# A change to a kernel

A Trainium2 kernel in Tile for eight cores. Each change is traced through the code before it is run; then its result is given, and at the end why.

## The inputs

From the reference program:

~~~python
D_MODEL = 1024
BATCH = 1
SEQ = 512
DEPTH = 2
GRID_W = 64
CTX_LEN = 256
EPS = 1e-6
CONV_DIM = 512
CONV_K = 31
MLSTM_HEADS = 4
MLSTM_DIM = 1024
MLSTM_HEAD_DIM = MLSTM_DIM // MLSTM_HEADS
MLSTM_CHUNK = 64
M_INIT = -1e30
ATTN_HEADS = 8
ATTN_KV_HEADS = 2
ATTN_GROUP = ATTN_HEADS // ATTN_KV_HEADS
ATTN_HEAD_DIM = 64
ATTN_DIM = ATTN_HEADS * ATTN_HEAD_DIM
KV_DIM = ATTN_KV_HEADS * ATTN_HEAD_DIM
Q_BLOCK = 128
ROPE_THETA = 10000.0
D_FF = 2816
FFN_CONV_K = 3
N_BRANCH = 3
IN_SIZES = (2 * CONV_DIM, 3 * MLSTM_DIM, MLSTM_DIM, 4 * MLSTM_HEADS, ATTN_DIM, KV_DIM, KV_DIM, N_BRANCH * D_MODEL)
N_IN = sum(IN_SIZES)
kernel_name = "hybrid_conv_mlstm_gqa_prefix_dit_block"
_drawn_inputs = setup_float32
def setup_float32(seed: int = 0) -> dict:
    key = jax.random.key(0)
    ks = jax.random.split(key, 32)
    f32 = jnp.float32
    D = D_MODEL
    L = DEPTH
    def nrm(i, shape, scale):
        return jax.random.normal(ks[i], shape, f32) * scale
    fb = jnp.linspace(3.0, 6.0, MLSTM_HEADS, dtype=f32)
    zh = jnp.zeros((MLSTM_HEADS,), f32)
    gate_base = jnp.concatenate([zh, fb, zh, fb])
    return {
        "x": nrm(0, (BATCH, SEQ, D), 1.0),
        "c": nrm(1, (BATCH, D), 1.0),
        "ctx": nrm(2, (BATCH, CTX_LEN, D), 1.0),
        "c_ctx": nrm(3, (D,), 1.0),
        "ada_w": nrm(4, (L, D, 6 * D), 0.5 * D ** -0.5),
        "ada_b": nrm(5, (L, 6 * D), 0.02),
        "norm1_w": 1.0 + nrm(6, (L, D), 0.02),
        "norm2_w": 1.0 + nrm(7, (L, D), 0.02),
        "w_in": nrm(8, (L, D, N_IN), D ** -0.5),
        "branch_gate_b": nrm(9, (L, N_BRANCH * D), 0.02),
        "conv_dw_w": nrm(10, (L, CONV_K, CONV_DIM), CONV_K ** -0.5),
        "conv_dw_b": nrm(11, (L, CONV_DIM), 0.02),
        "conv_ln_w": 1.0 + nrm(12, (L, CONV_DIM), 0.02),
        "conv_ln_b": nrm(13, (L, CONV_DIM), 0.02),
        "w_conv_out": nrm(14, (L, CONV_DIM, D), CONV_DIM ** -0.5),
        "mlstm_gate_b": gate_base + nrm(15, (L, 4 * MLSTM_HEADS), 0.1),
        "mlstm_norm_w": 1.0 + nrm(16, (L, MLSTM_DIM), 0.02),
        "w_mlstm_out": nrm(17, (L, MLSTM_DIM, D), MLSTM_DIM ** -0.5),
        "q_norm_w": 1.0 + nrm(18, (L, ATTN_HEAD_DIM), 0.02),
        "k_norm_w": 1.0 + nrm(19, (L, ATTN_HEAD_DIM), 0.02),
        "w_attn_out": nrm(20, (L, ATTN_DIM, D), ATTN_DIM ** -0.5),
        "w_out": nrm(21, (L, D, D), D ** -0.5),
        "ffn_w_up": nrm(22, (L, D, 2 * D_FF), D ** -0.5),
        "ffn_conv_w": nrm(23, (L, FFN_CONV_K, 2 * D_FF), FFN_CONV_K ** -0.5),
        "ffn_conv_b": nrm(24, (L, 2 * D_FF), 0.02),
        "ffn_w_down": nrm(25, (L, D_FF, D), D_FF ** -0.5),
    }
def setup_float32(seed=0):
    import zlib
    import numpy as np
    out = dict(_drawn_inputs(seed))
    spreads = {}
    factors = {'norm1_w': 7.08,
     'norm2_w': 6.32,
     'branch_gate_b': 8.0,
     'conv_dw_b': 8.0,
     'conv_ln_w': 8.0,
     'conv_ln_b': 8.0,
     'mlstm_norm_w': 8.0,
     'q_norm_w': 8.0,
     'k_norm_w': 8.0,
     'ffn_conv_b': 6.809}
    for name, (base, spread) in spreads.items():
        noise = np.random.default_rng([zlib.crc32(name.encode()), seed]).standard_normal(out[name].shape)
        drawn = base * np.exp(spread * noise) if base else spread * noise
        out[name] = jnp.asarray(drawn.astype(out[name].dtype))
    for name, factor in factors.items():
        out[name] = (out[name] * factor).astype(out[name].dtype)
    return out
def setup_inputs():
    return {k: jnp.asarray(v).astype(jnp.bfloat16) for k, v in setup_float32(0).items()}
~~~

## The kernel

This version passes the check below.

~~~python
import numpy as np
import ml_dtypes
import concourse.bass as bass
from concourse import mybir
BF = mybir.dt.bfloat16
H = mybir.dt.float16
F32 = mybir.dt.float32
ACTF = mybir.ActivationFunctionType
ALU = mybir.AluOpType
AXX = mybir.AxisListType.X
RG = [list(range(8))]
ALL8 = ("core_a", "core_b", "hbm")
EPS = 1e-6
P = 128
BIG = 1e30
A_N1, A_N2, A_ADAB, A_C, A_CC = 0, 8, 16, 22, 30
NA = 38
R_BGB, R_LNW, R_LNB, R_CDB, R_QK, R_FW, R_FB, R_DW, R_MN = 0, 3, 7, 11, 12, 13, 31, 37, 68
NB = 69
C_Q, C_K, C_V, C_AV, C_G, C_AQ, C_AK, C_CA, C_CG, C_MO, C_BG = (
    0, 256, 512, 640, 704, 720, 784, 848, 912, 976, 1104)
NWI = 1488
def input_shard_spec():
    return {
        "x": (None, ALL8, None),
        "ctx": (None, ALL8, None),
        "ada_w": (None, None, ALL8),
        "ada_b": (None, ALL8),
        "conv_dw_w": (None, None, ALL8),
        "conv_dw_b": (None, ALL8),
    }
def _constants():
    i = np.arange(P)
    ident = np.eye(P, dtype=np.float32)
    tri_f = (i[:, None] <= i[None, :]).astype(np.float32)
    tri_b = (i[:, None] >= i[None, :]).astype(np.float32)
    msk_f = np.where(tri_f > 0, 0.0, BIG).astype(np.float32)
    msk_b = np.where(tri_b > 0, 0.0, BIG).astype(np.float32)
    row = np.repeat(np.arange(8, dtype=np.float32), 64)
    col = np.tile(np.arange(64, dtype=np.float32), 8)
    inv = (10000.0 ** (-np.arange(16, dtype=np.float32) / 16)).astype(np.float32)
    ang = np.concatenate([row[:, None] * inv, col[:, None] * inv], axis=-1)
    cos = np.tile(np.cos(ang).T, (4, 1)).astype(np.float32)
    sin = np.tile(np.sin(ang).T, (4, 1)).astype(np.float32)
    f32 = np.concatenate([ident, tri_f, tri_b, msk_f, msk_b], axis=1)
    cs16 = np.concatenate([cos, sin], axis=1).astype(np.float16)
    bf = ml_dtypes.bfloat16
    eye2 = (i[:, None] % 64 == np.arange(64)[None, :]).astype(np.float32)
    rot = np.zeros((P, P), np.float32)
    for m in range(P):
        b, j = m // 64 * 64, m % 64
        if j < 32:
            rot[b + j + 32, m] = -1.0
        else:
            rot[b + j - 32, m] = 1.0
    bones = (i[:, None] // 64 == i[None, :] // 64).astype(np.float32)
    ones = np.ones((P, P), np.float32)
    b16 = np.concatenate([ident, eye2, rot, bones, ones], axis=1).astype(bf)
    sel = np.zeros((8, P, 4), np.float32)
    for c in range(8):
        sel[c, :, c // 2] = 1.0
    return f32, b16, sel, cs16
def kernel(tc, ins, outs):
    nc = tc.nc
    V, S, G, T, SP = nc.vector, nc.scalar, nc.gpsimd, nc.tensor, nc.sync
    pid = SP.partition_id()
    f32c, b16c, selc, cs16c = _constants()
    d_f32 = nc.inline_tensor(f32c, name="cst_f32")
    d_b16 = nc.inline_tensor(b16c, name="cst_b16")
    d_sel = nc.inline_tensor(selc.reshape(8 * P, 4), name="cst_sel")
    d_cs = nc.inline_tensor(cs16c, name="cst_cs")
    import contextlib
    es = contextlib.ExitStack()
    with es:
        es.enter_context(nc.allow_low_precision(reason="16-bit stages feeding 16-bit matmuls"))
        cp = es.enter_context(tc.sbuf_pool(name="const", bufs=1))
        wp = es.enter_context(tc.sbuf_pool(name="weights", bufs=1))
        ap_ = es.enter_context(tc.sbuf_pool(name="acts", bufs=1))
        rp = es.enter_context(tc.sbuf_pool(name="rot", bufs=2))
        psA = es.enter_context(tc.psum_pool(name="psA", bufs=4))
        psB = es.enter_context(tc.psum_pool(name="psB", bufs=4))
        def pa(name="pa"):
            return psA.tile([P, 512], F32, name=name, tag="A")
        def pb(name="pb"):
            return psB.tile([P, 512], F32, name=name, tag="B")
        def bcast(ap, axis, n):
            a = ap.unsqueeze(axis)
            shp = list(a.shape)
            shp[axis] = n
            return a.broadcast_to(shp)
        def v8(ap, n):
            return ap.rearrange("p (r t) -> p r t", t=n)
        def set_log():
            S.preload_act_table_set("natural_log_exp_and_others")
        def set_silu():
            S.preload_act_table_set("silu_and_others")
        def after(first, then):
            tc.add_manual_dep(first.ins, then.ins.name,
                              mybir.DependencyInfo(mybir.DependencyClass.Sync, mybir.DependencyReason.DATA),
                              reason="keep weight loads out of the exchange")
        wa, va, vb, wi, wg16, wca, wml, wo, wu, wd = {}, {}, {}, {}, {}, {}, {}, {}, {}, {}
        def load_ada(l):
            wa[l] = wp.tile([P, 8, 768], BF, name=f"wa{l}", tag=f"X{l}")
            SP.dma_start(out=wa[l][:], in_=ins["ada_w"][l].rearrange("(k p) n -> p k n", p=P))
        def load_va(l, q):
            t = cp.tile([NA, P], BF, name=f"va{l}")
            va[l] = t
            for r, n, src in ([(A_C, 8, ins["c"][0]), (A_CC, 8, ins["c_ctx"])] if l == 0 else []) + [
                    (A_ADAB, 6, ins["ada_b"][l]), (A_N1, 8, ins["norm1_w"][l]), (A_N2, 8, ins["norm2_w"][l])]:
                q.dma_start(out=t[r:r + n, :], in_=src.rearrange("(r n) -> r n", n=P))
        def load_vb(l):
            t = vb[l]
            def ld(r, n, src, w=P):
                SP.dma_start(out=t[r:r + n, 0:w], in_=src)
            ld(R_CDB, 1, ins["conv_dw_b"][l:l + 1, :], 64)
            ld(R_DW, 31, ins["conv_dw_w"][l], 64)
            ld(R_BGB, 3, ins["branch_gate_b"][l].rearrange("(r n) -> r n", r=3)[:, bass.ds(pid * P, P)])
            ld(R_MN, 1, ins["mlstm_norm_w"][l:l + 1, bass.ds(pid * P, P)])
            SP.dma_start(out=t[R_QK:R_QK + 1, 0:64], in_=ins["q_norm_w"][l:l + 1, :])
            SP.dma_start(out=t[R_QK:R_QK + 1, 64:128], in_=ins["k_norm_w"][l:l + 1, :])
            ld(R_LNW, 4, ins["conv_ln_w"][l].rearrange("(r n) -> r n", n=P))
            ld(R_LNB, 4, ins["conv_ln_b"][l].rearrange("(r n) -> r n", n=P))
            for h in range(2):
                for b in range(3):
                    w = P if b < 2 else 96
                    o = h * 2816 + b * P
                    ld(R_FW + (h * 3 + b) * 3, 3, ins["ffn_conv_w"][l][:, bass.ds(pid * 352 + o, w)], w)
                o = h * 2816
                ld(R_FB + h * 3, 2, ins["ffn_conv_b"][l][bass.ds(pid * 352 + o, 256)].rearrange("(r n) -> r n", n=P))
                ld(R_FB + h * 3 + 2, 1, ins["ffn_conv_b"][l:l + 1, bass.ds(pid * 352 + o + 256, 96)], 96)
        def load_win(l):
            t = wp.tile([P, 8, NWI], BF, name=f"wi{l}", tag="wi")
            wi[l] = t
            w = ins["w_in"][l]
            def ld(c0, n, off):
                SP.dma_start(out=t[:, :, c0:c0 + n],
                             in_=w[:, bass.ds(off, n)].rearrange("(k p) n -> p k n", p=P))
            h = pid // 2
            kv = pid // 4
            ld(C_CA, 64, pid * 64)
            ld(C_CG, 64, pid * 64 + 512)
            ld(C_MO, 128, pid * 128 + 4096)
            for i in range(3):
                ld(C_BG + 128 * i, 128, pid * 128 + (5904 + 1024 * i))
            g = wp.tile([P, 8, 16], BF, name=f"wg{l}", tag="wg")
            wg16[l] = g
            SP.dma_start(out=g[:], in_=w[:, 5120:5136].rearrange("(k p) n -> p k n", p=P))
            ld(C_V, 128, pid * 128 + 3072)
            ld(C_AV, 64, kv * 64 + 5776)
            ld(C_AQ, 64, pid * 64 + 5136)
            ld(C_AK, 64, kv * 64 + 5648)
            ld(C_Q, 256, h * 256 + 1024)
            ld(C_K, 256, h * 256 + 2048)
        def load_wca(l):
            wca[l] = wp.tile([P, 8, 1024], BF, name=f"wca{l}", tag="X0")
            d = SP.dma_start(out=wca[l][:, 0:4], in_=ins["w_attn_out"][l].rearrange("(k p) n -> p k n", p=P))
            SP.dma_start(out=wca[l][:, 4:8], in_=ins["w_conv_out"][l].rearrange("(k p) n -> p k n", p=P))
            return d
        def load_wml(l):
            wml[l] = wp.tile([P, 8, 1024], BF, name=f"wml{l}", tag="X1")
            return SP.dma_start(out=wml[l][:], in_=ins["w_mlstm_out"][l].rearrange("(k p) n -> p k n", p=P))
        def load_wo(l):
            wo[l] = wp.tile([P, 8, 1024], BF, name=f"wo{l}", tag="X2")
            return SP.dma_start(out=wo[l][:], in_=ins["w_out"][l].rearrange("(k p) n -> p k n", p=P))
        def load_ffn(l):
            wu[l] = wp.tile([P, 8, 704], BF, name=f"wu{l}", tag="wu")
            for h in range(2):
                d = SP.dma_start(out=wu[l][:, :, 352 * h:352 * h + 352],
                                 in_=ins["ffn_w_up"][l][:, bass.ds(pid * 352 + 2816 * h, 352)].rearrange("(k p) n -> p k n", p=P))
            wd[l] = wp.tile([P, 3, 1024], BF, name=f"wd{l}", tag="wd")
            SP.dma_start(out=wd[l][:, 0:2, :],
                         in_=ins["ffn_w_down"][l][bass.ds(pid * 352, 256), :].rearrange("(k p) n -> p k n", p=P))
            SP.dma_start(out=wd[l][0:96, 2, :], in_=ins["ffn_w_down"][l][bass.ds(pid * 352 + 256, 96), :])
            return d
        cb = cp.tile([P, 576], BF, name="cb")
        cf = cp.tile([P, 640], F32, name="cf")
        cs16 = cp.tile([P, 1024], H, name="cs16")
        xn = ap_.tile([96, 1024], BF, name="xn", tag="rs")
        sel = cp.tile([P, 4], F32, name="sel")
        gb16 = cp.tile([P, 2, 16], BF, name="gb16")
        for l in range(2):
            vb[l] = cp.tile([P, P], BF, name=f"vb{l}")
            V.memset(vb[l][:], 0.0)
        SP.dma_start(out=cb[:], in_=d_b16[:, :])
        load_va(0, S)
        SP.dma_start(out=xn[0:32], in_=ins["ctx"][0])
        SP.dma_start(out=xn[32:96], in_=ins["x"][0])
        load_ada(0)
        SP.dma_start(out=sel[:], in_=d_sel[bass.ds(pid * P, P), :])
        gbf = ins["mlstm_gate_b"].rearrange("l n -> (l n)").unsqueeze(0).broadcast_to([P, 32])
        SP.dma_start(out=gb16[:].rearrange("p l n -> p (l n)"), in_=gbf)
        load_win(0)
        load_vb(0)
        SP.dma_start(out=cf[:], in_=d_f32[:, :])
        SP.dma_start(out=cs16[:], in_=d_cs[:, :])
        load_ada(1)
        load_va(1, SP)
        load_wo(0)
        load_ffn(0)
        load_vb(1)
        ident, eye2, rot, bones, ones = (cb[:, 0:128], cb[:, 128:192], cb[:, 192:320], cb[:, 320:448], cb[:, 448:576])
        identf, tri, msk = cf[:, 0:128], (cf[:, 128:256], cf[:, 256:384]), (cf[:, 384:512], cf[:, 512:640])
        cosT, sinT = cs16[:, 0:512], cs16[:, 512:1024]
        eps = cp.tile([P, 1], F32, name="eps")
        V.memset(eps[:], EPS)
        onesf = cp.tile([P, P], F32, name="onesf")
        V.memset(onesf[:], 1.0)
        zero6 = cp.tile([P, 6], F32, name="zero6")
        V.memset(zero6[:], 0.0)
        st = cp.tile([P, 6, 64], F32, name="st")
        G.memset(st[:], 0.0)
        mr = cp.tile([64, 768], F32, name="mr")
        G.memset(mr[:], 0.0)
        NU = 15 + 256 + 15 + 512 + 16
        ub = cp.tile([P, NU], H, name="ub")
        G.memset(ub[:], 0.0)
        avt = cp.tile([P, 6, P], H, name="avt")
        G.memset(avt[:], 1.0)
        vv = cp.tile([P, 6, 130], H, name="vv")
        G.memset(vv[:], 1.0)
        kta = cp.tile([P, 768], H, name="kta")
        G.memset(kta[:], 1.0)
        qta = cp.tile([P, 768], H, name="qta")
        warm = cp.tile([P, 6], F32, name="warm")
        G.partition_broadcast(warm[:], zero6[0:1, :])
        xt = cp.tile([P, 8, 96], F32, name="xt")
        pst = psA.tile([P, 8, 96], BF, name="pst", tag="A")
        for k in range(8):
            T.transpose(pst[:, k, :], xn[0:96, k * P:(k + 1) * P], ident[0:96, 0:96])
        V.tensor_copy(xt[:], pst[:])
        vta, vt, wdg, mods, A1, A2, gbs = {}, {}, {}, {}, {}, {}, {}
        def rsqrt_act(out, in_, scale):
            S.activation(out, in_, ACTF.Ln, bias=eps[0:in_.shape[0], :], scale=scale)
            S.activation(out, out, ACTF.Exp, scale=-0.5)
        def prep_va(l):
            n = NA if l == 0 else A_C
            ps = psA.tile([P, P], BF, name="psva", tag="A")
            T.transpose(ps[:, 0:n], va[l][0:n, :], ident[0:n, 0:n])
            vta[l] = cp.tile([P, NA], F32, name=f"vta{l}")
            V.tensor_copy(vta[l][:, 0:n], ps[:, 0:n])
        def prep_vb(l):
            ps = psA.tile([P, P], BF, name="psvb", tag="A")
            T.transpose(ps[:], vb[l][:], ident)
            t = cp.tile([P, P], F32, name=f"vt{l}")
            vt[l] = t
            V.tensor_copy(t[:], ps[:])
            V.tensor_scalar(t[0:64, R_QK:R_QK + 1], t[0:64, R_QK:R_QK + 1], 0.125, None, ALU.mult)
            V.tensor_scalar(t[:, R_BGB:R_BGB + 3], t[:, R_BGB:R_BGB + 3], 0.5, None, ALU.mult)
            V.tensor_scalar(t[:, R_MN:R_MN + 1], t[:, R_MN:R_MN + 1], 0.5, None, ALU.mult)
            w2 = cp.tile([P, 16], F32, name=f"w2{l}")
            V.memset(w2[:], 0.0)
            V.tensor_scalar(w2[0:64, 0:16], t[0:64, R_DW:R_DW + 31:2], 0.5, None, ALU.mult)
            V.tensor_scalar(w2[64:128, 0:15], t[0:64, R_DW + 1:R_DW + 31:2], 0.5, None, ALU.mult)
            wdg[l] = cp.tile([P, 16, 64], BF, name=f"wdg{l}", tag="wdg")
            V.tensor_tensor(wdg[l][:], bcast(eye2, 1, 16), bcast(w2[:], 2, 64), ALU.mult)
        def prep_gates(l):
            tmp = rp.tile([P, 8, 4, 4], F32, name="gtmp", tag="w512", bufs=2)
            V.tensor_tensor(tmp[:].rearrange("p k a h -> p (k a) h"),
                            wg16[l][:].rearrange("p k (a h) -> p (k a) h", h=4),
                            bcast(sel[:], 1, 32), ALU.mult)
            V.tensor_reduce(wi[l][:, :, C_G:C_G + 4], tmp[:], AXX, ALU.add)
            tmp2 = rp.tile([P, 4, 4], F32, name="gtmp2")
            V.tensor_tensor(tmp2[:], gb16[:, l].rearrange("p (a h) -> p a h", h=4), bcast(sel[:], 1, 4), ALU.mult)
            gbs[l] = cp.tile([P, 4], F32, name=f"gbs{l}")
            V.tensor_reduce(gbs[l][:], tmp2[:], AXX, ALU.add)
        def exchange(out, in_, stream=None, **kw):
            with tc.collective(replica_groups=RG, shared_outs=[out], sems=1, stream=stream) as cc:
                (recv,) = cc.sems
                inc = cc.remote_dma_broadcast_einops(out, in_, remote_sem=recv, **kw)
                cc.wait_inc(recv, inc, acquire=[out])
        silu = cp.tile([P, 8, 4], H, name="silu")
        def prep_silu():
            cT = vta[0][:, A_C:A_C + 16].rearrange("p (v k) -> p k v", v=2)
            ce = cp.tile([P, 8, 2], F32, name="ce")
            V.tensor_scalar(ce[:], cT, -80.0, None, ALU.max)
            S.activation(ce[:], ce[:], ACTF.Exp, scale=-1.0)
            V.tensor_scalar(ce[:], ce[:], 1.0, None, ALU.add)
            V.reciprocal(ce[:], ce[:])
            V.tensor_tensor(ce[:], cT, ce[:], ALU.mult)
            V.tensor_copy(silu[:, :, 0:2], ce[:])
            V.tensor_tensor(silu[:, :, 2:4], ce[:], silu[:, :, 0:2], ALU.subtract)
        def ada(l):
            ps = pa("psada")
            for i in range(6):
                for k in range(8):
                    T.matmul(ps[:, 4 * i:4 * i + 4], wa[l][:, k, i * P:(i + 1) * P], silu[:, k, :],
                             start=(k == 0), stop=(k == 7))
            ms = cp.tile([P, 6, 2], F32, name=f"ms{l}")
            p3 = ps[:, 0:24].rearrange("p (i v) -> p i v", v=4)
            V.tensor_tensor(ms[:], p3[:, :, 2:4], bcast(vta[l][:, A_ADAB:A_ADAB + 6], 2, 2), ALU.add)
            V.tensor_tensor(ms[:], ms[:], p3[:, :, 0:2], ALU.add)
            gm = cp.tile([P, 8, 12], F32, name=f"gm{l}")
            exchange(gm[:], ms[:].rearrange("p i v -> p (i v)"), stream="m", repeat="R p f -> S p R f")
            m = gm[:].rearrange("p r w -> p (r w)").rearrange("p (c k v) -> p c k v", c=6, k=8)
            mods[l] = m
            for D, c, r in ((A1, 1, A_N1), (A2, 4, A_N2)):
                D[l] = cp.tile([P, 8, 2], F32, name=f"A{c}{l}")
                V.scalar_tensor_tensor(D[l][:], m[:, c], 1.0, bcast(vta[l][:, r:r + 8], 2, 2), ALU.add, ALU.mult)
        def norm_gather(l, which, t0):
            Tn = 96 - t0
            g = ap_.tile([P, 8, 8, Tn], H, name=f"G{which}{l}", tag="g")
            sq = rp.tile([P, 8, 96], BF, name="sq", tag="b96", bufs=3)
            ps = pa("psn")
            for hf in range(2):
                hs = slice(4 * hf, 4 * hf + 4)
                S.activation(sq[:, hs, 0:Tn], xt[:, hs, t0:96], ACTF.Square)
                for k in range(4 * hf, 4 * hf + 4):
                    T.matmul(ps[:, 0:Tn], ones, sq[:, k, 0:Tn], start=(k == 0), stop=(k == 7))
            r = rp.tile([P, 96], F32, name="rn")
            rsqrt_act(r[:, 0:Tn], ps[:, 0:Tn], 1.0 / 1024)
            hs_ = rp.tile([P, 8, Tn], H, name=f"hs{Tn}", tag="b96", bufs=3)
            V.tensor_tensor(hs_[:], xt[:, :, t0:96], bcast(r[:, 0:Tn], 1, 8), ALU.mult)
            exchange(g[:], hs_[:], repeat="R p k t -> S p R k t")
            return g
        def affine(l, which, g, A, shc, t0):
            Tn = 96 - t0
            m = mods[l]
            gl = []
            for k in range(8):
                t = ap_.tile([P, 768], H, name=f"gl{which}{l}{k}", tag=f"gl{k}")
                last = V.tensor_scalar(v8(t[:, 256:768], 64), g[:, :, k, 32 - t0:Tn], A[:, k, 0:1], m[:, shc, k, 0:1],
                                       ALU.mult, ALU.add)
                gl.append(t)
            if t0 == 0:
                for k in range(8):
                    last = V.tensor_scalar(v8(gl[k][:, 0:256], 32), g[:, :, k, 0:32], A[:, k, 1:2], m[:, shc, k, 1:2],
                                           ALU.mult, ALU.add)
            return gl, last
        set_log()
        g_first = norm_gather(0, 1, 0)
        prep_va(0)
        prep_silu()
        ada(0)
        load_wca(0)
        def layer(l, g):
            want = l == 0
            t0 = 0 if want else 32
            Tn = 96 - t0
            xs, cs_ = slice(32 - t0, Tn), slice(0, 32 - t0)
            W = wi[l]
            set_silu()
            gl, aff = affine(l, 1, g, A1[l], 0, 0)
            if not want:
                after(aff, load_ffn(1))
                load_wo(1)
            prep_vb(l)
            def proj(c0, n, do_c=True, pool=pa):
                px = pool("px")
                for k in range(8):
                    T.matmul(px[0:n, :], W[:, k, c0:c0 + n], gl[k][:, 256:768], start=(k == 0), stop=(k == 7))
                pc = None
                if do_c:
                    pc = pool("pc")
                    for k in range(8):
                        T.matmul(pc[0:n, 0:256], W[:, k, c0:c0 + n], gl[k][:, 0:256], start=(k == 0), stop=(k == 7))
                return px, pc
            snd = ap_.tile([P, 8, 6, Tn], H, name=f"snd{l}", tag="g")
            rx = ap_.tile([P, 8, 6, Tn], H, name=f"rx{l}", tag="q23")
            px, pc = proj(C_CA, 128, want)
            segs = [(px, 286, 512, xs, 64)]
            if want:
                segs.append((pc, 15, 256, cs_, 32))
            for ps, o, n, *_ in segs:
                e = rp.tile([P, 512], H, name="ce_", tag="b512", bufs=6)
                S.activation(e[0:64, 0:n], ps[64:128, 0:n], ACTF.Tanh, scale=0.5)
                V.scalar_tensor_tensor(ub[0:64, o:o + n], e[0:64, 0:n], 1.0, ps[0:64, 0:n], ALU.add, ALU.mult)
                V.tensor_copy(ub[64:128, o - 1:o - 1 + n], ub[0:64, o:o + n])
            for i in range(4):
                px, pc = proj(C_MO + 128 * i, 128, want)
                bias = 0.0 if i == 0 else vt[l][:, R_BGB + i - 1:R_BGB + i]
                S.activation(snd[:, :, 2 + i, xs], v8(px[:], 64), ACTF.Tanh, scale=0.5, bias=bias)
                if want:
                    S.activation(snd[:, :, 2 + i, cs_], v8(pc[:, 0:256], 32), ACTF.Tanh, scale=0.5, bias=bias)
                w = vt[l][:, R_MN:R_MN + 1] if i == 0 else 0.5
                V.tensor_scalar(snd[:, :, 2 + i, :], snd[:, :, 2 + i, :], w, w, ALU.mult, ALU.add)
            exchange(rx[:, :, 2:6, :], snd[:, :, 2:6, :], stream="c", rearrange="R p S b t -> S p R b t")
            prep_gates(l)
            gt = ap_.tile([P, 6, 4], F32, name=f"gt{l}", tag="gt")
            for pr in range(3):
                ps = pb("psvg")
                for j in range(2):
                    b = pr * 2 + j
                    for k in range(8):
                        T.matmul(ps[:, 196 * j:196 * j + 196], gl[k][:, b * P:(b + 1) * P], W[:, k, C_V:C_V + 196], start=(k == 0), stop=(k == 7))
                p3 = ps[:, 0:392].rearrange("p (j c) -> p j c", j=2)
                V.tensor_tensor(gt[:, 2 * pr:2 * pr + 2, :], p3[:, :, 192:196], bcast(gbs[l][:], 1, 2), ALU.add)
                S.copy(vv[:, 2 * pr:2 * pr + 2, 0:128], p3[:, :, 0:128])
                V.tensor_copy(avt[:, 2 * pr:2 * pr + 2, 64:128], p3[:, :, 128:192])
            set_log()
            fpre = gt[:, :, 1:4:2]
            lf = ap_.tile([P, 2, 6], F32, name=f"lf{l}", tag="lf")
            lfv = lf[:].rearrange("p d b -> p b d")
            t1 = ap_.tile([P, 6, 2], F32, name=f"t1{l}", tag="t1")
            S.activation(t1[:], fpre, ACTF.Abs)
            S.activation(t1[:], t1[:], ACTF.Exp, scale=-1.0)
            S.activation(t1[:], t1[:], ACTF.Ln, bias=1.0)
            V.scalar_tensor_tensor(lfv, fpre, 0.0, t1[:], ALU.min, ALU.subtract)
            aqk = proj(C_AQ, 128, True, pb)
            asq = []
            for ps, n in zip(aqk, (512, 256)):
                sq = rp.tile([P, 512], BF, name="asq", tag="b512", bufs=6)
                S.activation(sq[:, 0:n], ps[:, 0:n], ACTF.Square)
                asq.append(sq)
            psc = pb("psc")
            for d in range(2):
                T.matmul(psc[:, 6 * d:6 * d + 6], tri[d], lf[:, d, :], start=True, stop=True)
            T.matmul(psc[:, 12:24], onesf[:], lf[:].rearrange("p d b -> p (d b)"), start=True, stop=True)
            tot = ap_.tile([P, 2, 6], F32, name=f"tot{l}", tag="tot")
            V.tensor_copy(tot[:].rearrange("p d b -> p (d b)"), psc[:, 12:24])
            ex = ap_.tile([P, 2, 6], F32, name=f"ex{l}", tag="ex")
            V.tensor_tensor_scan(ex[:, 0, :], tot[:, 0, :], zero6[:], 0.0, ALU.add, ALU.add)
            V.tensor_tensor_scan(ex[:, 1, 1::-1], tot[:, 1, 1::-1], zero6[:, 0:2], 0.0, ALU.add, ALU.add)
            V.tensor_tensor_scan(ex[:, 1, 5:1:-1], tot[:, 1, 5:1:-1], zero6[:, 0:4], ex[:, 1, 0:1], ALU.add, ALU.add)
            V.tensor_tensor(ex[:], ex[:], tot[:], ALU.subtract)
            fc = ap_.tile([P, 2, 6], F32, name=f"fc{l}", tag="fc")
            V.tensor_tensor(fc[:], psc[:, 0:12].rearrange("p (d b) -> p d b", d=2), ex[:], ALU.add)
            aa = ap_.tile([P, 2, 6], F32, name=f"aa{l}", tag="aa")
            V.tensor_tensor(aa[:], gt[:, :, 0:4:2].rearrange("p b d -> p d b"), fc[:], ALU.subtract)
            V.tensor_copy(st[:, :, 0:64:32], aa[:].rearrange("p d b -> p b d"))
            ar = []
            for sq, n in zip(asq, (512, 256)):
                p2 = pb("p2") if n == 512 else pa("p2")
                T.matmul(p2[:, 0:n], bones, sq[:, 0:n], start=True, stop=True)
                r = rp.tile([P, 512], F32, name="ar", tag="w512", bufs=2)
                rsqrt_act(r[:, 0:n], p2[:, 0:n], 1.0 / 64)
                ar.append(r)
            ay = []
            for ps, r, n in zip(aqk, ar, (512, 256)):
                y = rp.tile([P, 512], H, name="ay", tag="b512", bufs=6)
                V.scalar_tensor_tensor(y[:, 0:n], ps[:, 0:n], vt[l][:, R_QK:R_QK + 1], r[:, 0:n], ALU.mult, ALU.mult)
                ay.append(y)
            qt = ap_.tile([P, 2, 768], H, name=f"qt{l}", tag="qt")
            kt = ap_.tile([P, 2, 768], H, name=f"kt{l}", tag="kt")
            def project_q(j):
                px, pc = proj(C_Q + 128 * j, 128, want)
                S.copy(qt[:, j, 256:768], px[:])
                if want:
                    S.copy(qt[:, j, 0:256], pc[:, 0:256])
            def project_k(j):
                px, pc = proj(C_K + 128 * j, 128)
                V.tensor_scalar(kt[:, j, 256:768], px[:], 1.0 / 16, None, ALU.mult)
                S.mul(kt[:, j, 0:256], pc[:, 0:256], 1.0 / 16)
            project_q(0)
            rs = ap_.tile([64, 768], F32, name=f"rs{l}", tag="rs")
            for b0, nb in ((0, 2), (2, 4)):
                ps = pb("psr")
                for j in range(nb):
                    T.transpose(ps[0:64, j * P:(j + 1) * P], st[:, b0 + j, :], identf)
                V.tensor_copy(rs[0:33, b0 * P:(b0 + nb) * P], ps[0:33, 0:nb * P])
            V.tensor_tensor_scan(mr[0:1, :], rs[0:1, :], rs[0:1, :], -1e30, ALU.max, ALU.max)
            V.tensor_tensor_scan(mr[32:33, 255::-1], rs[32:33, 255::-1], rs[32:33, 255::-1], -1e30, ALU.max, ALU.max)
            V.tensor_tensor_scan(mr[32:33, 767:255:-1], rs[32:33, 767:255:-1], rs[32:33, 767:255:-1], mr[32:33, 0:1],
                                 ALU.max, ALU.max)
            mb = []
            for d in range(2):
                t = ap_.tile([P, 768], F32, name=f"mb{d}{l}", tag=f"mb{d}")
                G.partition_broadcast(t[:], mr[32 * d:32 * d + 1, :])
                mb.append(t)
            y = ay[0]
            p3 = pb("p3")
            T.matmul(p3[:], rot, y[:], start=True, stop=True)
            a = rp.tile([P, 512], H, name="ac", tag="b512", bufs=6)
            V.tensor_tensor(a[:], y[:], cosT, ALU.mult)
            b = rp.tile([P, 512], F32, name="as", tag="w512", bufs=2)
            V.tensor_tensor(b[:], p3[:], sinT, ALU.mult)
            V.tensor_tensor(qta[0:64, 256:768], a[0:64], b[0:64], ALU.add)
            V.tensor_tensor(kta[0:64, 256:768], a[64:128], b[64:128], ALU.add)
            V.tensor_copy(qta[0:64, 0:256], ay[1][0:64, 0:256])
            V.tensor_copy(kta[0:64, 0:256], ay[1][64:128, 0:256])
            project_q(1)
            project_k(0)
            psm = pb("psmt")
            for b in range(6):
                T.transpose(psm[:, 64 * b:64 * b + 64], mr[:, b * P:(b + 1) * P], identf[0:64, 0:64])
            emc = ap_.tile([P, 2, 6], F32, name=f"emc{l}", tag="emc")
            V.tensor_tensor(emc[:], psm[:, 0:384].rearrange("p (b w) -> p w b", w=64)[:, 0:64:32, :], fc[:], ALU.add)
            V.tensor_scalar(emc[:], emc[:], -80.0, None, ALU.max)
            S.activation(emc[:], emc[:], ACTF.Exp, scale=-1.0)
            project_k(1)
            if want:
                load_wml_after = None
            PT = {}
            def weights(lo, nq, tile_):
                PT[lo] = tile_
                n = nq * P
                q0 = lo // P
                for sb in range(q0 + nq):
                    i = sb - q0
                    for d in range(2):
                        bias = aa[:, d, sb:sb + 1]
                        o = tile_[:, d, sb, :]
                        if i < 0:
                            S.activation(o[:, 0:n], mb[d][:, lo:lo + n], ACTF.Exp, scale=-1.0, bias=bias)
                            continue
                        dg = rp.tile([P, P], F32, name="dg", tag="dg", bufs=4)
                        V.scalar_tensor_tensor(dg[:], mb[d][:, lo + i * P:lo + (i + 1) * P], bias, msk[d], ALU.subtract, ALU.max)
                        S.activation(o[:, i * P:(i + 1) * P], dg[:], ACTF.Exp, scale=-1.0)
                        oa, ob = ((i + 1) * P, n) if d == 0 else (0, i * P)
                        if ob > oa:
                            S.activation(o[:, oa:ob], mb[d][:, lo + oa:lo + ob], ACTF.Exp, scale=-1.0, bias=bias)
            def scores(lo, nq):
                n = nq * P
                q0 = lo // P
                for sb in range(q0 + nq):
                    p1 = pa("ms")
                    for j in range(2):
                        T.matmul(p1[:, 0:n], kt[:, j, sb * P:(sb + 1) * P], qt[:, j, lo:lo + n], start=(j == 0), stop=(j == 1))
                    i = sb - q0
                    for d in range(2):
                        a, b = (0, n) if i < 0 else ((i * P, n) if d == 0 else (0, (i + 1) * P))
                        o = PT[lo][:, d, sb, a:b]
                        V.tensor_tensor(o, p1[:, a:b], o, ALU.mult)
            def readout(lo, nq):
                q0 = lo // P
                pt_ = psB.tile([P, 512], BF, name="pht", tag="B")
                for i in range(nq):
                    tb = q0 + i
                    ps = pb("num")
                    for d in range(2):
                        if d == 0:
                            sbs = list(range(tb + 1))
                        elif lo:
                            sbs = [0, 1] + list(range(tb, 6))
                        else:
                            sbs = list(range(tb, 2))
                        for sb in sbs:
                            T.matmul(ps[:, 129 * d:129 * d + 129], PT[lo][:, d, sb, i * P:(i + 1) * P], vv[:, sb, 0:129],
                                     start=(sb == sbs[0]), stop=(sb == sbs[-1]))
                    dn = rp.tile([P, 2], F32, name="dnm", bufs=4)
                    S.activation(dn[:], ps[:, 128:258:129], ACTF.Abs)
                    V.tensor_tensor(dn[:], dn[:], emc[:, :, tb], ALU.max)
                    V.reciprocal(dn[:], dn[:])
                    h0 = rp.tile([P, P], F32, name="h0", tag="dg", bufs=4)
                    S.activation(h0[:], ps[:, 0:128], ACTF.Copy, scale=dn[:, 0:1])
                    h1 = rp.tile([P, P], BF, name="h1", bufs=2)
                    V.scalar_tensor_tensor(h1[:], ps[:, 129:257], dn[:, 1:2], h0[:], ALU.mult, ALU.add)
                    T.transpose(pt_[:, i * P:(i + 1) * P], h1[:], ident)
                tt, tn = (xs, 64) if lo else (cs_, 32)
                V.tensor_copy(snd[:, :, 1, tt].bitcast(BF), v8(pt_[:, 0:nq * P], tn))
            weights(256, 4, ap_.tile([P, 2, 6, 512], H, name=f"PTx{l}", tag="q01"))
            if want:
                weights(0, 2, ap_.tile([P, 2, 2, 256], H, name=f"PTc{l}", tag="ptc"))
            nm = ap_.tile([P, 6], F32, name=f"nm{l}", tag="nm")
            for qb in range(0 if want else 2, 6):
                p1 = pa("s1")
                T.matmul(p1[:, 0:256], qta[0:64, qb * P:(qb + 1) * P], kta[0:64, 0:256], start=True, stop=True)
                V.reduce_max(nm[:, qb:qb + 1], p1[:, 0:256], AXX)
                if qb >= 2:
                    p2 = pb("s2")
                    T.matmul(p2[:], qta[0:64, qb * P:(qb + 1) * P], kta[0:64, 256:768], start=True, stop=True)
                    t = rp.tile([P, 1], F32, name="nm2")
                    V.reduce_max(t[:], p2[:], AXX)
                    V.tensor_tensor(nm[:, qb:qb + 1], nm[:, qb:qb + 1], t[:], ALU.max)
            for _, o, n, tt, tn in segs:
                ps = pb("pcv")
                for j in range(16):
                    T.matmul(ps[0:64, 0:n], wdg[l][:, j, :], ub[:, o - 15 + 2 * j:o - 15 + 2 * j + n],
                             start=(j == 0), stop=(j == 15))
                S.activation(snd[0:64, :, 0, tt], v8(ps[0:64, 0:n], tn), ACTF.Identity, bias=vt[l][0:64, R_CDB:R_CDB + 1])
            exchange(rx[0:64, :, 0, :], snd[0:64, :, 0, :], stream="c", rearrange="R p S t -> S p R t")
            pr_ = pb("pnm")
            for j in range(4):
                T.transpose(pr_[0:1, j * P:(j + 1) * P], nm[:, 2 + j:3 + j], identf)
            V.tensor_scalar(qta[64:65, 256:768], pr_[0:1, 0:512], -1.0, None, ALU.mult)
            if want:
                pr_ = pb("pnm")
                for j in range(2):
                    T.transpose(pr_[0:1, j * P:(j + 1) * P], nm[:, j:j + 1], identf)
                V.tensor_scalar(qta[64:65, 0:256], pr_[0:1, 0:256], -1.0, None, ALU.mult)
            scores(256, 4)
            for lo, b0, nb in ((256, 2, 4), (0, 0, 2)):
                if lo == 0 and not want:
                    continue
                n = nb * P
                po = pb("po")
                kbs = 6 if lo else 2
                for kb in range(kbs):
                    p1 = pa("sT")
                    T.matmul(p1[:, 0:n], kta[0:65, kb * P:(kb + 1) * P], qta[0:65, lo:lo + n], start=True, stop=True)
                    pe = rp.tile([P, 512], H, name="pexp", tag="b512", bufs=6)
                    S.activation(pe[:, 0:n], p1[:, 0:n], ACTF.Exp)
                    T.matmul(po[:, 0:n], avt[:, kb, :], pe[:, 0:n], start=(kb == 0), stop=(kb == kbs - 1))
                dn = rp.tile([P, 512], F32, name="dn", tag="w512", bufs=2)
                S.activation(dn[64:128, 0:n], po[0:64, 0:n], ACTF.Ln)
                S.activation(dn[64:128, 0:n], dn[64:128, 0:n], ACTF.Exp, scale=-1.0)
                tt, tn = (xs, 64) if lo else (cs_, 32)
                V.tensor_tensor(snd[64:128, :, 0, tt], v8(po[64:128, 0:n], tn), v8(dn[64:128, 0:n], tn), ALU.mult)
            exchange(rx[64:128, :, 0, :], snd[64:128, :, 0, :], stream="a", rearrange="R p S t -> S p R t")
            if want:
                scores(0, 2)
                readout(0, 2)
            readout(256, 4)
            exchange(rx[:, :, 1, :], snd[:, :, 1, :], stream="h", rearrange="R p S t -> S p R t")
            if want:
                prep_va(1)
                ada(1)
                load_wml(0)
                load_win(1)
            ps = pa("psl")
            for r in range(8):
                T.matmul(ps[:, 0:Tn], ones[0:64, :], rx[0:64, r, 0, :], start=(r == 0), stop=(r == 7))
            mu = rp.tile([P, 96], F32, name="mu")
            V.tensor_scalar(mu[:, 0:Tn], ps[:, 0:Tn], 1.0 / 512, None, ALU.mult)
            xc = rp.tile([P, 4, 96], F32, name="xc", tag="t96", bufs=4)
            for j in range(2):
                V.tensor_tensor(xc[64 * j:64 * j + 64, :, 0:Tn], rx[0:64, j:8:2, 0, :], bcast(mu[0:64, 0:Tn], 1, 4), ALU.subtract)
            sq = rp.tile([P, 4, 96], BF, name="sqc", tag="b96", bufs=3)
            S.activation(sq[:, :, 0:Tn], xc[:, :, 0:Tn], ACTF.Square)
            ps = pa("psl2")
            for r in range(4):
                T.matmul(ps[:, 0:Tn], ones, sq[:, r, 0:Tn], start=(r == 0), stop=(r == 3))
            rl = rp.tile([P, 96], F32, name="rl")
            rsqrt_act(rl[:, 0:Tn], ps[:, 0:Tn], 1.0 / 512)
            at = rp.tile([P, 4, 96], H, name="at", tag="b96", bufs=3)
            for j in range(2):
                V.tensor_copy(at[64 * j:64 * j + 64, :, 0:Tn], rx[64:128, j:8:2, 0, :])
            V.tensor_tensor(xc[:, :, 0:Tn], xc[:, :, 0:Tn], bcast(rl[:, 0:Tn], 1, 4), ALU.mult)
            V.tensor_tensor(xc[:, :, 0:Tn], xc[:, :, 0:Tn], bcast(vt[l][:, R_LNW:R_LNW + 4], 2, Tn), ALU.mult)
            V.tensor_tensor(xc[:, :, 0:Tn], xc[:, :, 0:Tn], bcast(vt[l][:, R_LNB:R_LNB + 4], 2, Tn), ALU.add)
            zc = rp.tile([P, 4, 96], F32, name="zc", tag="t96", bufs=4)
            V.tensor_scalar(zc[:, :, 0:Tn], xc[:, :, 0:Tn], -40.0, None, ALU.max)
            S.activation(zc[:, :, 0:Tn], zc[:, :, 0:Tn], ACTF.Exp, scale=-1.0)
            S.activation(zc[:, :, 0:Tn], zc[:, :, 0:Tn], ACTF.Ln, bias=1.0)
            S.activation(zc[:, :, 0:Tn], zc[:, :, 0:Tn], ACTF.Exp, scale=-1.0)
            yc = rp.tile([P, 4, 96], H, name="yc", tag="yc", bufs=1)
            V.tensor_tensor(yc[:, :, 0:Tn], xc[:, :, 0:Tn], zc[:, :, 0:Tn], ALU.mult)
            def branch(pool, w, k0, nk, src, half):
                ps = pool("br")
                for j in range(4):
                    c0 = (half * 4 + j) * P
                    for r in range(nk):
                        T.matmul(ps[:, j * Tn:(j + 1) * Tn], w[:, k0 + r, c0:c0 + P], src[:, r, 0:Tn],
                                 start=(r == 0), stop=(r == nk - 1))
                return ps
            def gated(ps, half, i):
                t = rp.tile([P, 4, 96], F32, name=f"mt{i}", tag="t96", bufs=4)
                V.tensor_tensor(t[:, :, 0:Tn], ps[:, 0:4 * Tn].rearrange("p (j t) -> p j t", j=4),
                                rx[:, half * 4:half * 4 + 4, 3 + i, :], ALU.mult)
                return t
            bra = [branch(pb, wca[l], 0, 4, at, half) for half in range(2)]
            brc = [branch(pb, wca[l], 4, 4, yc, half) for half in range(2)]
            hm = rx[:, :, 1, :].bitcast(BF)
            sq = rp.tile([P, 8, 96], BF, name="sqm", tag="b96", bufs=3)
            S.activation(sq[:, :, 0:Tn], hm, ACTF.Square)
            y = ap_.tile([P, 8, 96], F32, name=f"ym{l}", tag="rs")
            V.tensor_tensor(y[:, :, 0:Tn], hm, rx[:, :, 2, :], ALU.mult)
            ps = pa("psm")
            for r in range(8):
                T.matmul(ps[:, (r // 2) * Tn:(r // 2 + 1) * Tn], ones, sq[:, r, 0:Tn], start=(r % 2 == 0), stop=(r % 2 == 1))
            rm = rp.tile([P, 4, 96], F32, name="rm", tag="t96", bufs=4)
            rsqrt_act(rm[:, :, 0:Tn], ps[:, 0:4 * Tn].rearrange("p (h t) -> p h t", h=4), 1.0 / 256)
            ymb = rp.tile([P, 8, 96], H, name="ymb", tag="b96", bufs=3)
            y4 = y[:].rearrange("p (h j) t -> p h j t", j=2)
            m4 = ymb[:].rearrange("p (h j) t -> p h j t", j=2)
            for j in range(2):
                V.tensor_tensor(m4[:, :, j, 0:Tn], y4[:, :, j, 0:Tn], rm[:, :, 0:Tn], ALU.mult)
            mg = rp.tile([P, 8, 96], H, name="mg", tag="b96", bufs=3)
            brm = [branch(pa, wml[l], 0, 8, ymb, half) for half in range(2)]
            part = []
            for half in range(2):
                ta, tb_ = gated(bra[half], half, 2), gated(brc[half], half, 0)
                V.tensor_tensor(ta[:, :, 0:Tn], ta[:, :, 0:Tn], tb_[:, :, 0:Tn], ALU.add)
                part.append(ta)
            for half in range(2):
                tm = gated(brm[half], half, 1)
                V.tensor_tensor(mg[:, half * 4:half * 4 + 4, 0:Tn], tm[:, :, 0:Tn], part[half][:, :, 0:Tn], ALU.add)
            def residual(ps, half, c):
                p4 = ps[:, 0:4 * Tn].rearrange("p (j t) -> p j t", j=4)
                hs = slice(half * 4, half * 4 + 4)
                t = rp.tile([P, 4, 96], F32, name="rst", tag="t96", bufs=4)
                for v, s in ((0, xs), (1, cs_)):
                    if s.stop > s.start:
                        V.tensor_tensor(t[:, :, s], p4[:, :, s], bcast(mods[l][:, c, hs, v], 2, s.stop - s.start), ALU.mult)
                V.tensor_tensor(xt[:, hs, t0:96], xt[:, hs, t0:96], t[:, :, 0:Tn], ALU.add)
            for half in range(2):
                residual(branch(pa, wo[l], 0, 8, mg, half), half, 2)
            g2 = norm_gather(l, 2, t0)
            set_silu()
            gl, aff = affine(l, 2, g2, A2[l], 3, t0)
            if want:
                after(aff, load_wca(1))
                load_wml(1)
            act01 = ap_.tile([P, 2, 768], BF, name=f"act01{l}", tag="qt")
            act2 = ap_.tile([P, 1, 768], BF, name=f"act2{l}", tag="kt")
            act = [act01[:, 0, :], act01[:, 1, :], act2[:, 0, :]]
            fsegs = [(256, 512)] + ([(0, 256)] if want else [])
            for i in range(3):
                n = P if i < 2 else 96
                if i != 1:
                    full = [ap_.tile([P, 768], F32, name=f"fy{hh}{i}{l}", tag=f"mb{hh}") for hh in range(2)]
                    bufs = {256: [f[:, 256:768] for f in full], 0: [f[:, 0:256] for f in full]}
                else:
                    half_ = ap_.tile([P, 768], F32, name=f"fyc{l}", tag="rs")
                    bufs = {256: [rp.tile([P, 512], F32, name=f"fyx{hh}", tag="w512", bufs=2) for hh in range(2)],
                            0: [half_[:, 0:256], half_[:, 256:512]]}
                for lo, w in fsegs:
                    ys = []
                    for hh in range(2):
                        ps = pa("psu")
                        for k in range(8):
                            c0 = hh * 352 + i * P
                            T.matmul(ps[0:n, 0:w], wu[l][:, k, c0:c0 + n], gl[k][:, lo:lo + w], start=(k == 0), stop=(k == 7))
                        y = bufs[lo][hh]
                        cw = R_FW + (hh * 3 + i) * 3
                        S.activation(y[0:n, 0:w], ps[0:n, 0:w], ACTF.Identity, scale=vt[l][0:n, cw + 1:cw + 2],
                                     bias=vt[l][0:n, R_FB + hh * 3 + i:R_FB + hh * 3 + i + 1])
                        V.scalar_tensor_tensor(y[0:n, 1:w], ps[0:n, 0:w - 1], vt[l][0:n, cw:cw + 1], y[0:n, 1:w],
                                               ALU.mult, ALU.add)
                        V.scalar_tensor_tensor(y[0:n, 0:w - 1], ps[0:n, 1:w], vt[l][0:n, cw + 2:cw + 3], y[0:n, 0:w - 1],
                                               ALU.mult, ALU.add)
                        ys.append(y)
                    S.activation(ys[1][0:n, 0:w], ys[1][0:n, 0:w], ACTF.Silu)
                    V.tensor_tensor(act[i][0:n, lo:lo + w], ys[0][0:n, 0:w], ys[1][0:n, 0:w], ALU.mult)
            snd2 = ap_.tile([P, 2, 8, 4, Tn], BF, name=f"snd2{l}", tag="q01")
            rx2 = ap_.tile([P, 2, 8, 4, Tn], BF, name=f"rx2{l}", tag="q23")
            for p in range(2):
                for j in range(4):
                    c0 = (p * 4 + j) * P
                    for lo, w in fsegs:
                        ps = pb("psd")
                        for i in range(3):
                            n = P if i < 2 else 96
                            T.matmul(ps[:, 0:w], wd[l][0:n, i, c0:c0 + P], act[i][0:n, lo:lo + w], start=(i == 0), stop=(i == 2))
                        if lo:
                            S.copy(snd2[:, p, :, j, xs], v8(ps[:, 0:w], 64))
                        else:
                            V.tensor_copy(snd2[:, p, :, j, cs_], v8(ps[:, 0:w], 32))
                exchange(rx2[:, p], snd2[:, p], stream="ca"[p], rearrange="R p S b t -> S p R b t")
            set_log()
            for p in range(2):
                ps = pa("pss")
                for r in range(8):
                    T.matmul(ps[:, 0:4 * Tn], ident, rx2[:, p, r].rearrange("p b t -> p (b t)"), start=(r == 0), stop=(r == 7))
                residual(ps, p, 5)
        layer(0, g_first)
        layer(1, norm_gather(1, 1, 0))
        os_ = ap_.tile([64, 1024], BF, name="os", tag="rs")
        for half in range(2):
            ps = pb("pso2")
            for j in range(4):
                T.transpose(ps[0:64, j * P:(j + 1) * P], xt[:, half * 4 + j, 32:96], identf)
            V.tensor_copy(os_[:, half * 512:(half + 1) * 512], ps[0:64, :])
        og = wp.tile([64, 8, 1024], BF, name="og", tag="X0")
        exchange(og[:], os_[:], repeat="R p f -> S p R f")
        SP.dma_start(out=outs[0][0].rearrange("(r p) d -> p r d", p=64), in_=og[:])
~~~

## The check

Each version is built for the chip and then run in the instruction-level simulator with its race detector on. The run must end, and the outputs must be finite and agree with the reference within bounds. A version can fail by a data race, a semaphore race, a deadlock, NaN or inf, wrong values, a read of memory that it has not written, or a refusal by the build. The simulator fills memory that was never written with NaN and refuses most reads of bytes that still belong to an earlier tile. Tile gives a tile its slot at its first write; tiles of one tag take their slots in the order in which the code first writes them, while other ready work may be reordered; a deadlock over slots is found when the kernel is built. The race detector takes semaphore waits and drains, with what follows from them, as order. Queue order serves between TensorE's matmuls and transposes, except in the row-tile case below; on another engine it does not order a compute instruction's write after an earlier compute instruction's read, whatever the distance. It also counts as data races, when nothing orders them, two engines on one PSUM bank and 32-partition quadrant, reads included; two matmuls from different row tiles of one tiling mode into one bank and quadrant; and two Pool instructions in which different Q7 cores both read or both write the same 16 partitions, the cores being counted from each operand's start partition. A wait on an engine's compute instruction covers its earlier compute instructions. Most reads of SBUF or PSUM bytes last written under another tensor's name are refused, padding included.

## Change 1, to the kernel above

~~~diff
--- before.py
+++ after.py
@@ -62,7 +62,7 @@
     return f32, b16, sel, cs16
 def kernel(tc, ins, outs):
     nc = tc.nc
-    V, S, G, T, SP = nc.vector, nc.scalar, nc.gpsimd, nc.tensor, nc.sync
+    V, G, T, SP = nc.vector, nc.gpsimd, nc.tensor, nc.sync
     pid = SP.partition_id()
     f32c, b16c, selc, cs16c = _constants()
     d_f32 = nc.inline_tensor(f32c, name="cst_f32")
@@ -90,12 +90,32 @@
             return a.broadcast_to(shp)
         def v8(ap, n):
             return ap.rearrange("p (r t) -> p r t", t=n)
+        nosync = mybir.DependencyInfo(mybir.DependencyClass.NoSync, mybir.DependencyReason.DATA)
+        class Act:
+            load, phase = None, []
+            def _do(self, i):
+                if self.load is not None:
+                    tc.add_manual_dep(i.ins, self.load.ins.name, nosync, reason="table order")
+                self.phase.append(i)
+                return i
+            def table(self, name):
+                i = nc.scalar.preload_act_table_set(name)
+                for j in self.phase:
+                    tc.add_manual_dep(i.ins, j.ins.name, nosync, reason="table order")
+                self.load, self.phase = i, []
+            def activation(self, *a, **k):
+                return self._do(nc.scalar.activation(*a, **k))
+            def copy(self, *a, **k):
+                return self._do(nc.scalar.copy(*a, **k))
+            def mul(self, *a, **k):
+                return self._do(nc.scalar.mul(*a, **k))
+        S = Act()
         def set_log():
-            S.preload_act_table_set("natural_log_exp_and_others")
+            S.table("natural_log_exp_and_others")
         def set_silu():
-            S.preload_act_table_set("silu_and_others")
+            S.table("silu_and_others")
         def after(first, then):
-            tc.add_manual_dep(first.ins, then.ins.name,
+            tc.add_manual_dep(then.ins, first.ins.name,
                               mybir.DependencyInfo(mybir.DependencyClass.Sync, mybir.DependencyReason.DATA),
                               reason="keep weight loads out of the exchange")
         wa, va, vb, wi, wg16, wca, wml, wo, wu, wd = {}, {}, {}, {}, {}, {}, {}, {}, {}, {}
@@ -182,7 +202,7 @@
             vb[l] = cp.tile([P, P], BF, name=f"vb{l}")
             V.memset(vb[l][:], 0.0)
         SP.dma_start(out=cb[:], in_=d_b16[:, :])
-        load_va(0, S)
+        load_va(0, nc.scalar)
         SP.dma_start(out=xn[0:32], in_=ins["ctx"][0])
         SP.dma_start(out=xn[32:96], in_=ins["x"][0])
         load_ada(0)
~~~

### Trace

**Step 1. The diff, in order.**
- Hunk 1 drops the name `S` for `nc.scalar`.
- Hunk 2a adds a `NoSync` record and a class `Act` with `load`, `phase`, `_do`, `table`, `activation`, `copy`, `mul`. It binds `S = Act()`.
- Hunk 2b makes `set_log` and `set_silu` call `S.table(...)`.
- Hunk 2c swaps the two instructions in `after`: `tc.add_manual_dep(then.ins, first.ins.name, ...)`, class Sync.
- Hunk 3 passes `nc.scalar` to `load_va(0, ...)`.
- No buffer, bank, tag, shape or index changes. Only scheduling edges change, plus one semaphore wait per `after`.

**Step 2. Does every use of `S` still resolve?** The uses are `S.activation`, `S.copy` (`vv`, `qt`, `snd2`), `S.mul` (`kt`), the two table functions, and `load_va(0, S)`. The last needed `q.dma_start`, which `Act` lacks, and hunk 3 passes `nc.scalar` instead. The wrappers forward `*a, **k` unchanged, so operands and their legality are those of before. `S` is bound before the first call, since nested functions look it up when called.

**Step 3. Class state.** `load, phase = None, []` is a class-level list, which could be shared between instances. There is one instance, and no activation precedes `set_log()` before `g_first`: the prologue uses V, G, T and DMA. The first `table` therefore loops over an empty list, then sets instance attributes. Each later `table` rebinds `self.phase` to a new list. The code needs `preload_act_table_set` to return an instruction with `.ins`; the lines of that method are not printed.

**Step 4. Which way does an edge point?** The signature is `add_manual_dep(from_inst, to_inst.name, ...)`. `issue_after(ins)` queues instructions behind `ins` by adding "a NoSync edge to `ins` from each instruction". So the from side is the later instruction and the named side is its predecessor. `_do` passes the activation with the load's name: the activation follows its table load. `table` passes the new load with each old activation's name: the load follows the phase. `after` now passes the load with `aff`'s name: the DMA waits for the affine. Under that reading the previous `after` held the affine for the DMA, which was also acyclic because that DMA needed only older readers. Every new edge now points from code-later to code-earlier.

**Step 5. The phases by hand.**
- Log phase 0 holds the Square, Ln and Exp of `norm_gather(0,1,0)` and the Exp of `prep_silu`.
- The silu load of layer 0 follows these. Its phase holds the tanh calls of `ce_` and `snd`, and three `S.copy` into `vv`.
- The next log load follows those. Its phase runs from `Abs` on `t1` through attention, readout, branch norms and the second `norm_gather`.
- The FFN silu phase holds Identity, Silu and the copies of `snd2`. The log load after it precedes `norm_gather(1,1,0)`.
- Layer 1 repeats this. The final log load has no later activation.

Each activation's data comes from code-earlier instructions, so data and manual edges agree in direction.

**Step 6. Can a slot wait close a cycle with the phase barriers?** This would need a write in one phase that waits for a release whose last reader is in a later phase.
- Tag `gl{k}`, one slot: gl of affine 1 is read last by `project_k(1)` in the log phase; affine 2 writes it code-later, just after `set_silu()`.
- Tag `g`: `G1`, `snd0`, `G2`, `G1` of layer 1, `snd1`; each one's last reader is code-earlier than the next write.
- Tag `q01`: `PTx` is read in `readout`, and `snd2` comes after. Tags `mb0/1`: read by `weights`, then `fy`. Tag `rs`: `xn`, `rs`, `ym`, `fyc`, then the same run and `os_`.

None looks forward across a phase.

**Step 7. Slots inside the long log phase.** In psB (4 banks), `aqk` holds two, `psc` one and `p2` one. `psr` comes after `psc` is read by `fc` and `p2` by `rsqrt_act`, so slots free. In `t96` (4), `xc`, `zc`, `rm` and `ta` fill it; `xc` and `zc` die at `yc`, `rm` at `ymb`. With `ta` of both halves held as `part`, `tb_` of each half is released by the add, leaving two for `tm`. In `b96` (3), `sqc`, `at`, `sqm`, `ymb`, `mg`: `sqc` dies at `psl2`, `at` at `bra`. All these releases are code-earlier than the write that needs them.

**Step 8. Could the reversed `after` stall SP?** In layer 0, `load_wca(1)` returns its first DMA into tag X0. It waits for `aff` of affine 2 and for the last reads of `wca[0]` in `branch`; both precede it in code. The second wca DMA writes a disjoint half. In layer 1, `load_ffn(1)` returns the DMA for `h = 1`. The `h = 0` DMA takes the `wu` slot once layer 0's `psu` matmuls are done, and the `h = 1` DMA additionally waits for `aff`. Suspicion: does `aff` need something behind that DMA on SP? `aff` needs `g`, `A1[1]` and `mods[1]`, from exchanges traced before it. Tile orders the queue with the edge known, and all cores run one program, so no peer's send that `aff` needs is placed behind this wait by a required edge. `load_wo(1)`, `wd` and `load_wml(1)` feed only later matmuls. That closes it.

**Step 9. Do removed or weaker edges open a race?** The old edge between `aff` and the weight DMA guarded no shared bytes: `aff` writes `gl`, the DMA writes `wu` or `wca`. Reads of those weights remain tracked by tile. NoSync edges add order on ACT only and remove no data wait. A different order on ACT changes no PSUM tracking, which Tile derives per bank.

**Step 10. Table correctness.** The Trainium skill warns that an activation missing from the active set returns a wrong result without a fault, and that loads are normally inserted where needed. Silu stays after the silu load; Ln, Exp and Abs stay after the log load. The phase edges tighten this.

**Step 11. Forecast.** The riskiest new access is the weight DMA held by `aff` on the SP queue; it closes because `tc.add_manual_dep(then.ins, first.ins.name, ...)` points backwards in code. The remaining risk is the edge direction or a missing return from the preload. No fault follows from the printed lines, so a pass is forecast.

Verdict before the run: it passes the check (chance of passing: 84 in 100).

### Result

The version passed the check.

## Why change 1 passed

A near version deadlocked:

~~~text
concourse.bass_interp.DeadlockException: Deadlock detected!
Tile wca0_335 (needed by I-336, InstDMACopy from kernel.py::176) is waiting for a slot of tag 'X0' of pool 'weights' (bufs=1); all of that tag's slots are held by wa0_133.
Tile wml0_1151 (needed by I-1152, InstDMACopy from kernel.py::181) is waiting for a slot of tag 'X1' of pool 'weights' (bufs=1); all of that tag's slots are held by wa1_172.
Tile wi1_1153 (needed by I-1154, InstDMACopy from kernel.py::156) is waiting for a slot of tag 'wi' of pool 'weights' (bufs=1); all of that tag's slots are held by wi0_137.
[cut]
~~~

From that version to this one:

~~~diff
--- before.py
+++ after.py
@@ -96,5 +96,5 @@
             def _do(self, i):
                 if self.load is not None:
-                    tc.add_manual_dep(self.load.ins, i.ins.name, nosync, reason="table order")
+                    tc.add_manual_dep(i.ins, self.load.ins.name, nosync, reason="table order")
                 self.phase.append(i)
                 return i
@@ -102,5 +102,5 @@
                 i = nc.scalar.preload_act_table_set(name)
                 for j in self.phase:
-                    tc.add_manual_dep(j.ins, i.ins.name, nosync, reason="table order")
+                    tc.add_manual_dep(i.ins, j.ins.name, nosync, reason="table order")
                 self.load, self.phase = i, []
             def activation(self, *a, **k):
@@ -116,5 +116,5 @@
             S.table("silu_and_others")
         def after(first, then):
-            tc.add_manual_dep(first.ins, then.ins.name,
+            tc.add_manual_dep(then.ins, first.ins.name,
                               mybir.DependencyInfo(mybir.DependencyClass.Sync, mybir.DependencyReason.DATA),
                               reason="keep weight loads out of the exchange")
~~~

The riskiest lines are the direction of the table-order edges. In `tc.add_manual_dep(a, b.name, ...)` the instruction passed first waits for the named one. This matches `issue_after(ins)`, which adds an edge "to `ins` from" each later instruction, and the near version's run agrees with it. Here `tc.add_manual_dep(i.ins, self.load.ins.name, ...)` makes an activation follow its table load, and `tc.add_manual_dep(i.ins, j.ins.name, ...)` makes the next load follow the closed phase. Both edges point to code written earlier, as the data does, so no cycle forms.

The near version had both turned round. Its `after` was that of the kernel above, which passes, so that third difference is not the fault. A load waited for its own activations, and each activation waited for the next load. The Square in `norm_gather(0, 1, 0)` waited for the first silu load, that load for its Tanh calls, and those for `gl`, `g` and so for that same Square.

The message names stuck slots rather than the cycle. Likely, with `prep_silu`'s Exp stuck, `ada(0)` never reads `wa0`, so `wca0` finds X0 held. `wa1` and `wi0` are held in the same way, as their readers also never run. The build found that deadlock, so that version gave no program for a chip.

The trace in hindsight. Step 4 decided it: the first argument is the later instruction, and every new edge points backwards in code. Step 5's phases recount correctly.

Step 6 is false at "`fyc`, then the same run and `os_`". Layer 1 has only the (256, 512) segment, whose `i == 1` buffers come from `rp`, so `fyc` is never written there, and `xn` is written once. The layer 1 order is `rs`, `ym`, `os_`. Its tag `g` list also stops at `snd1`, though layer 1's `G2` follows. Neither changes the finding.

Steps 3 and 8 rested on unprinted lines: what the preload returns and how Tile queues the sends. The pass settles the return and the edge direction.

To carry over. When a change adds manual dependencies, work out from the call's argument order which instruction waits, then check that every edge points the same way as the data, above all where one instruction both closes one phase and opens the next.
